# A change to a kernel

A Trainium2 kernel in Tile. Each change is traced through the code before it is run; then its result is given, and at the end why.

## The inputs

From the reference program:

~~~python
D_MODEL = 1024
BATCH = 1
SEQ = 512
DEPTH = 2
GRID_W = 64
CTX_LEN = 256
ROPE_DIM = 64
ROPE_BASE = 10000.0
EPS = 1e-6
HG_HEADS = 4
HG_DIM = 128
HG_W = HG_HEADS * HG_DIM
MLA_HEADS = 4
MLA_NOPE = 128
MLA_ROPE = ROPE_DIM
MLA_V = 128
MLA_Q_RANK = 384
MLA_KV_RANK = 256
DA_HEADS = 4
DA_DIM = ROPE_DIM
DA_V = 2 * DA_DIM
RT_HEADS = 4
RT_K = ROPE_DIM
RT_V = 128
MLP_HIDDEN = 4 * D_MODEL
CHUNK = 64
Q_BLOCK = 128
ADA_STD = 0.5
N_EVEN = (DEPTH + 1) // 2
N_ODD = DEPTH // 2
A_SPLITS = (HG_W, HG_W, HG_W, HG_W, HG_W, MLA_Q_RANK, MLA_KV_RANK, MLA_ROPE)
C_SPLITS = (DA_HEADS * 2 * DA_DIM, DA_HEADS * 2 * DA_DIM, DA_HEADS * DA_V,
            RT_HEADS * RT_K, RT_HEADS * RT_K, RT_HEADS * RT_V, RT_HEADS * RT_V)
A_IN = sum(A_SPLITS)
C_IN = sum(C_SPLITS)
MIX_W = HG_W + MLA_HEADS * MLA_V
kernel_name = "hybrid_hgrn2_mla_diffattn_retnet_dit"
~~~

The reference program's inputs, by name, type and shape:

~~~text
x: float32 [1, 512, 1024]
c: float32 [1, 1024]
ctx: float32 [1, 256, 1024]
c_ctx: float32 [1024]
ada_w: float32 [2, 1024, 6144]
ada_b: float32 [2, 6144]
norm_w: float32 [2, 2, 1024]
w_o: float32 [2, 1024, 1024]
mlp_w1: float32 [2, 1024, 4096]
mlp_w2: float32 [2, 4096, 1024]
a_w_in: float32 [1, 1024, 3264]
hg_lb: float32 [1, 2, 512]
hg_norm: float32 [1, 128]
mla_q_norm: float32 [1, 384]
mla_kv_norm: float32 [1, 256]
mla_w_uq: float32 [1, 384, 768]
mla_w_ukv: float32 [1, 256, 1024]
mla_qk_q: float32 [1, 192]
mla_qk_k: float32 [1, 192]
c_w_in: float32 [1, 1024, 3072]
da_lambda: float32 [1, 4, 64]
da_qk_q: float32 [1, 64]
da_qk_k: float32 [1, 64]
da_subln: float32 [1, 128]
rt_decay: float32 [1, 2, 4]
rt_norm: float32 [1, 128]
~~~

## The kernel

This version passes the check below. Parts that the changes do not touch are left out, as marked.

~~~python
import math
from contextlib import ExitStack
from itertools import islice
import numpy as np
import concourse.bass as bass
import concourse.tile as tile
from concourse import mybir
from concourse.masks import make_identity
from concourse._compat import with_exitstack
F32 = mybir.dt.float32
F32R = mybir.dt.float32r
I32 = mybir.dt.int32
U8 = mybir.dt.uint8
AF = mybir.ActivationFunctionType
ALU = mybir.AluOpType
AX = mybir.AxisListType
P = 128
D = 1024
KT = 8
NC = 256
NL = 512
T = NC + NL
NT = T // P
LAT, CTX, ONE, TWO = range(4)
BOTH = (CTX, LAT)
ONLY = (LAT,)
HALVES = (ONE, TWO)
SIZE = {CTX: NC, LAT: NL, ONE: NC, TWO: NC}
TILES = {CTX: (0, 1), LAT: (2, 3, 4, 5), ONE: (2, 3), TWO: (4, 5)}
MOD = {CTX: slice(1, 2), LAT: slice(0, 1), ONE: slice(0, 1), TWO: slice(0, 1)}
EPS = 1e-6
LAM_INIT = 0.8 - 0.6 * math.exp(-0.3)
SHUF = [(i + 16) % 32 for i in range(32)]
PACE = math.inf, 4.5
RATIO0, RATIO1, RATIO2 = 1.1, 1.6, 1.2
FILL0, FILL1 = 12, 6
NLAST, NFIRST = (2, 3), (3, 2)
T1 = "mm", "st"
BANKS = {"mm": 2, "sc": 2, "tr": 1, "st": 1, "pv": 1, "ad": 1}
PASSES = ((0, 0), (0, 1), (1, 0))
def seg_of(i):
    return (CTX, i) if i < 2 else (LAT, i - 2)
def chain(*gens):
    for g in gens:
        yield from g
def steps(items):
    for cost, fn in items:
        fn()
        yield cost
class Duo:
    def __init__(self, t):
        self.t = t
    def at(self, j, s):
        if s in HALVES:
            return self.t[LAT][:, j, (s - ONE) * NC:(s - ONE + 1) * NC]
        return self.t[s][:, j, :]
    def tok(self, j, i):
        s, k = seg_of(i)
        return self.t[s][:, j, k * P:(k + 1) * P]
class Plane:
    def __init__(self, duo, j):
        self.duo, self.j = duo, j
    def at(self, s):
        return self.duo.at(self.j, s)
    def tok(self, i):
        return self.duo.tok(self.j, i)
class Kernel:
    def __init__(self, ctx, tc, a):
        self.tc, self.nc, self.a = tc, tc.nc, a
        ec = ctx.enter_context
        self.cp = ec(tc.tile_pool(name="const", bufs=1))
        self.wp = ec(tc.tile_pool(name="weights", bufs=1))
        self.tp = ec(tc.tile_pool(name="work", bufs=1))
        self.sp = ec(tc.tile_pool(name="small", bufs=1))
        self.pp = ec(tc.tile_pool(name="psum", bufs=1, space=bass.MemoryType.PSUM))
        self.dp = ec(tc.tile_pool(name="dram", bufs=1, space=bass.MemoryType.DRAM))
        self.n, self.side = 0, 1
        self.clock, self.pace, self.background = 0.0, PACE[0], iter(())
    def uid(self, s):
        self.n += 1
        return f"{s}_{self.n}"
    def ps(self, tag="mm"):
        return self.pp.tile([P, 512], F32, tag=tag, name=self.uid(tag), bufs=BANKS[tag])
    def side_ps(self):
        return self.ps("tr" if self.side == 0 else "st")
    def lat(self, dt=F32, shape=(P, 2, NL)):
        return self.tp.tile(list(shape), dt, tag="lat", name=self.uid("lat"), bufs=20)
    def cx(self, dt=F32, shape=(P, 2, NC)):
        return self.tp.tile(list(shape), dt, tag="ctx", name=self.uid("ctx"), bufs=20)
    def pieces(self, dt=F32):
        return self.wp.tile([P, 2, 512], dt, tag="ast", name=self.uid("ast"), bufs=5)
    def tmp(self, n=NL, dt=F32):
        if self.side == 0:
            return self.ptile(n)
        tag, bufs = ("tmp", 4) if n > NC else ("tmpc", 4)
        return self.tp.tile([P, n], dt, tag=tag, name=self.uid(tag), bufs=bufs)
    def ptile(self, n=NL):
        return self.tp.tile([P, NL], F32, tag="p", name=self.uid("p"), bufs=9)[:, :n]
    def duo(self, dt=F32, segs=BOTH):
        t = {}
        if CTX in segs:
            t[CTX] = self.cx(dt)
        t[LAT] = self.lat(dt)
        return Duo(t)
    def small(self, cols, tag=None, bufs=24, dt=F32):
        tag = tag or f"sm{self.side}"
        shape = [P, cols] if isinstance(cols, int) else [P] + list(cols)
        return self.sp.tile(shape, dt, tag=tag, name=self.uid(tag), bufs=bufs)
    def tick(self, cost):
        self.clock += cost
        while self.clock >= self.pace:
            self.clock -= self.pace
            next(self.background, None)
    def run(self, gen):
        for c in gen:
            self.tick(c)
    def step(self, gen, side):
        self.side = side
        c = next(gen, None)
        self.side = 1
        return c
    def mix(self, main, fill, ratio):
        done = [0.0, 0.0]
        gens = [iter(main), iter(fill)]
        while gens[0] is not None or gens[1] is not None:
            i = 0 if gens[1] is None or (gens[0] is not None and done[0] * ratio <= done[1]) else 1
            c = self.step(gens[i], i)
            if c is None:
                gens[i] = None
            else:
                done[i] += c
                yield c
    def weave(self, main, fill, ratio):
        self.run(self.mix(main, fill, ratio))
    def braid(self, main, fill, ratio):
        gens, done, wait, seen = [iter(main), iter(fill)], [0.0, 0.0], [None, None], set()
        while gens[0] is not None or gens[1] is not None:
            free = [gens[i] is not None and (wait[i] is None or wait[i] in seen) for i in range(2)]
            assert any(free)
            i = 0 if free[0] and (not free[1] or done[0] * ratio <= done[1]) else 1
            c = self.step(gens[i], i)
            if c is None:
                gens[i] = None
            elif isinstance(c, tuple):
                if c[0] == "set":
                    seen.add(c[1])
                else:
                    wait[i] = c[1]
            else:
                done[i] += c
                self.tick(c)
    def load(self, name, shape, dt=F32):
        t = self.cp.tile(list(shape), dt, tag=name, name=name)
        self.nc.sync.dma_start(t, self.a[name])
        return t
    def constants(self):
        nc, cp = self.nc, self.cp
        self.cmod = self.load("cmod", (P, 2, KT))
        self.ident = cp.tile([P, P], F32, tag="ident", name="ident")
        make_identity(nc, self.ident)
        self.ones = cp.tile([P, 32], F32, tag="ones", name="ones")
        nc.vector.memset(self.ones, 1.0)
        self.half = cp.tile([P, 32], F32, tag="half", name="half")
# ... lines 164 to 166 left out
        self.pick = cp.tile([P, 2, 32], F32, tag="pick", name="pick")
# ... lines 168 to 172 left out
    def constants2(self):
        self.cos = self.load("cos", (P, NL))
        self.sin = self.load("sin", (P, NL))
        m = self.tmp(NC)[:, :160]
        self.nc.sync.dma_start(m, self.a["masks"])
        self.masks = self.cp.tile([P, 5, 32], U8, tag="masks", name="masks")
        self.nc.vector.tensor_copy(self.masks.rearrange("p a b -> p (a b)"), m)
        self.pv = self.load("pvec", (P, 20))
        self.lbr = self.load("hg_lb", (P, 8))
    def stage(self, src):
        t = self.wp.tile([P, 512], F32, tag="wst", name=self.uid("wst"), bufs=3)
        self.nc.sync.dma_start(t[:, :src.shape[-1]], src)
        return t[:, :src.shape[-1]]
    def weight(self, src, n=P):
        nc, cols = self.nc, src.shape[-1]
        per = 512 // n
        pieces = {}
        def get(part, k):
            c = k // per
            if c not in pieces:
                w = min(512, cols - c * 512)
                st = self.stage(src[:, c * 512:c * 512 + w])
                hi = self.wp.tile([P, 512], F32R, tag="whi", name=self.uid("whi"), bufs=6)
                lo = self.wp.tile([P, 512], F32R, tag="wlo", name=self.uid("wlo"), bufs=6)
                nc.scalar.copy(hi[:, :w], st)
                (nc.gpsimd if n == P else nc.vector).tensor_sub(lo[:, :w], st, hi[:, :w].bitcast(F32))
                pieces[c] = (hi, lo)
            return pieces[c][part][:, (k % per) * n:(k % per + 1) * n]
        return get
    def preload(self, *ws):
        for w in ws:
            w(0, 0)
            w(0, 4)
        return ws
    def linear(self, w, xs, segs, evac, cut=None):
        nk = len(xs)
        for s in segs:
            o = self.ps()[:, :SIZE[s]]
            for k in range(nk):
                if k == cut:
                    yield k * 3 * SIZE[s] / 2400
                for j, (wp, xp) in enumerate(PASSES):
                    self.nc.tensor.matmul(o, lhsT=w(wp, k), rhs=xs[k].at(xp, s),
                                          start=(k == 0 and j == 0), stop=(k == nk - 1 and j == 2))
            evac(s, o)
            yield (nk - (cut or 0)) * 3 * SIZE[s] / 2400
    def linears(self, items, xs, segs, ready):
        nk = len(xs)
        for s in segs:
# ... lines 222 to 233 left out
            yield len(items) * nk * 3 * SIZE[s] / 2400
    def token_major(self, w, xs, n, evac, ready=None, lead=0):
        nk = len(xs)
        outs = {}
        if ready is not None:
            next(ready)
        for k in range(nk + lead):
            if ready is not None and k in (lead - 1, lead):
                next(ready)
            cost = 0.0
            for i, tag in zip(range(NT), ("sc", "sc", "tr", "pv", "ad", "mm")):
                kk = k if i < 2 else k - lead
                if not 0 <= kk < nk:
                    continue
                if kk == 0:
                    outs[i] = self.ps(tag)[:, :n]
                for j, (wp, xp) in enumerate(PASSES):
                    self.nc.tensor.matmul(outs[i], lhsT=xs[kk].tok(xp, i), rhs=w(wp, kk),
                                          start=(kk == 0 and j == 0), stop=(kk == nk - 1 and j == 2))
                cost += 3 * n / 2400
            if k < nk + lead - 1:
                yield cost
        for i in range(NT):
            evac(i, outs[i])
        yield cost
    def token_pairs(self, w, xs, evac):
        nk = len(xs)
        for p in range(NT // 2):
            o = self.ps()
            for c in range(2):
                for k in range(nk):
                    for j, (wp, xp) in enumerate(PASSES):
                        self.nc.tensor.matmul(o[:, c * NC:(c + 1) * NC], lhsT=xs[k].tok(xp, 2 * p + c), rhs=w(wp, k),
                                              start=(k == 0 and j == 0), stop=(k == nk - 1 and j == 2))
                if c == 0:
                    yield nk * 3 * NC / 2400
            evac(p, o)
            yield nk * 3 * NC / 2400
    def split(self, hi, lo, src):
        self.nc.scalar.copy(hi, src)
        self.nc.vector.tensor_sub(lo, src, hi.bitcast(F32))
    def split_scaled(self, hi, lo, src, w):
        self.nc.scalar.activation(hi, src, AF.Identity, scale=w)
        self.nc.vector.scalar_tensor_tensor(lo, src, w, hi.bitcast(F32), op0=ALU.mult, op1=ALU.subtract)
# ... lines 278 to 305 left out
    def rstd(self, st, n, eps=EPS, epscol=None):
        m = self.small(tuple(st.shape[1:]))
        if epscol is None:
            self.nc.vector.tensor_scalar(m, st, 1.0 / n, eps, op0=ALU.mult, op1=ALU.add)
        else:
            self.nc.vector.scalar_tensor_tensor(m, st, 1.0 / n, epscol, op0=ALU.mult, op1=ALU.add)
        if len(m.shape) > 2:
            m = m.rearrange("p a b -> p (a b)")
        return self.rsqrt(m, m.shape[1])
    def spread(self, cols, s, tag=None):
        o = self.ps(tag) if tag else self.side_ps()
        for k in range(len(TILES[s])):
            self.nc.tensor.transpose(o[:, k * P:(k + 1) * P], cols(k), self.ident)
        return o[:, :SIZE[s]]
    def rows(self, r, s, first=0, tag=None):
        return self.spread(lambda k: r[:, TILES[s][k] - first:TILES[s][k] - first + 1].to_broadcast([P, P]), s, tag)
    def add_square(self, acc, s, x, first):
        if first:
            acc[s] = self.tmp(SIZE[s])
            self.nc.scalar.activation(acc[s], x, AF.Square)
        else:
            sq = self.tmp(SIZE[s])
            self.nc.scalar.activation(sq, x, AF.Square)
            self.nc.vector.tensor_add(acc[s], acc[s], sq)
    def norm_sums(self, acc, segs):
        return self.rstd(self.stats(acc, segs), D), TILES[segs[0]][0]
    def norm_apply(self, h, x, A, sh, s, bc, ks=range(KT)):
        nc = self.nc
        for k in ks:
            t = self.tmp(SIZE[s])
            hi, lo = h[k].at(0, s), h[k].at(1, s)
            nc.vector.scalar_tensor_tensor(t, x[k].at(s), A[:, k, MOD[s]], bc, op0=ALU.mult, op1=ALU.mult)
            nc.scalar.activation(hi, t, AF.Identity, bias=sh[:, k, MOD[s]])
            nc.vector.scalar_tensor_tensor(lo, t, sh[:, k, MOD[s]], hi.bitcast(F32), op0=ALU.add, op1=ALU.subtract)
    def norm(self, x, A, sh, bc):
        h = [self.duo(F32R, tuple(bc) if CTX in bc else ONLY) for _ in range(KT)]
        def gen():
            first, second = bc
            self.norm_apply(h, x, A, sh, first, bc[first]())
            yield
            o = bc[second]()
            yield
            self.norm_apply(h, x, A, sh, second, o)
            yield
        return h, gen()
    def last_linears(self, items, segs, acc, tag, tag2):
        first, second = segs
        for w, xs, ev in items:
            self.run(self.linear(w, xs, (first,), ev))
        for i, (w, xs, ev) in enumerate(items):
# ... lines 356 to 363 left out
    def ada_setup(self):
        nc = self.nc
        s = self.small((2, KT))
        nc.scalar.activation(s, self.cmod, AF.Sigmoid)
        self.cc = self.cp.tile([P, KT, 32], F32, tag="cc", name="cc")
        nc.vector.memset(self.cc, 0.0)
        for r in range(2):
            nc.vector.tensor_mul(self.cc[:, :, r], self.cmod[:, r, :], s[:, r, :])
        self.mod = [self.cp.tile([P, 48, 2], F32, tag=f"mod{l}", name=f"mod{l}") for l in range(2)]
        self.A = [[self.cp.tile([P, KT, 2], F32, tag=f"A{l}{n}", name=f"A{l}{n}") for n in range(2)] for l in range(2)]
    def ada_out(self, l, firsts, n, o, pin=lambda ins: ins):
        nc = self.nc
        tr = self.tmp()[:, :32 * n * len(firsts)]
# ... lines 377 to 387 left out
    def ada_load(self, c):
        tiles = []
        for i in range(4):
            w = self.pieces() if c == 3 and i else self.lat()
            self.nc.sync.dma_start(w.rearrange("p a b -> p (a b)"), self.a["ada_w0"][c, i])
            tiles.append(w.rearrange("p a (g n) -> p a g n", g=4))
        return tiles
    def ada_first(self, c, tiles):
        o = self.ps()[:, :P]
        for k in range(KT):
            for g in range(4):
                self.nc.tensor.matmul(o[32 * g:32 * g + 32, :], lhsT=self.cc[:, k, :], rhs=tiles[k // 2][:, k % 2, g, :],
                                      start=(k == 0), stop=(k == KT - 1), tile_position=(0, 32 * g))
            if k % 2:
                yield 0.6
        self.ada_out(0, (2 * c, 8 + 2 * c), 2, o)
    def ada_sums(self):
        nc, pin = self.nc, self.tc.keep_in_program_order
        src = [(rnd, k, j) for rnd in range(3, 6) for k in range(KT) for j in range(2)]
        tiles = []
        def load():
            if src:
                rnd, k, j = src.pop(0)
                tiles.append(self.pieces())
                nc.sync.dma_start(tiles[-1].rearrange("p a b -> p (a b)"), self.a["ada_w"][rnd - 1, k, j])
# ... lines 413 to 433 left out
            o = self.ps("ad")
# ... lines 435 to 445 left out
        src = [(rnd, k) for rnd in range(1, 3) for k in range(KT)]
        tiles, o = [], None
# ... lines 448 to 458 left out
                    o = self.ps("ad")
# ... lines 460 to 464 left out
    def hg_bounds(self):
        nc = self.nc
        d, s = self.small(8), self.small(8)
        nc.vector.tensor_sub(d, self.lbr, self.lbr)
        nc.scalar.activation(d, d, AF.Exp)
        nc.vector.reciprocal(s, d)
        nc.vector.tensor_mul(d, d, s)
        self.lb = self.cp.tile([P, 8], F32, tag="lb", name="lb")
        nc.vector.tensor_sub(self.lb, d, d)
        self.oml = self.cp.tile([P, 8], F32, tag="oml", name="oml")
        nc.vector.tensor_scalar(self.oml, self.lb, -1.0, 1.0, op0=ALU.mult, op1=ALU.add)
    def silu_gate(self, w, h, segs, out, norm_col):
        nc = self.nc
        def ev(s, z):
            sg = self.tmp(SIZE[s])
            nc.scalar.activation(sg, z, AF.Sigmoid)
            if norm_col is None:
                nc.vector.tensor_mul(out(s), z, sg)
            else:
                nc.vector.scalar_tensor_tensor(out(s), z, norm_col, sg, op0=ALU.mult, op1=ALU.mult)
        return self.linear(w, h, segs, ev)
    def gated_out(self, o, G, s, out):
        nc = self.nc
        f = TILES[s][0]
        sq, t = self.tmp(SIZE[s]), self.tmp(SIZE[s])
        nc.scalar.activation(sq, o, AF.Square)
        nc.vector.tensor_mul(t, o, G)
        r = self.rstd(self.stats({s: sq}, (s,)), P)
        yield 2.5
        nc.vector.tensor_mul(out, t, self.rows(r, s, f))
    @staticmethod
    def view(t, off, dims):
        return bass.AP(t.tensor, t[:].offset + off, [list(t[:].ap[0])] + [list(x) for x in dims])
    def level(self, o, kx, qx, w=32, flip=0):
        for c in range(NT):
            for g in range(0, P, w):
                self.nc.tensor.matmul(o[g:g + w, c * w:(c + 1) * w], lhsT=kx(c, g), rhs=qx(c, g ^ w if flip else g),
                                      start=True, stop=True, tile_position=(0, g))
        return o.rearrange("p (c j) -> p c j", j=w)
# ... lines 504 to 507 left out
                o, c = self.ps("sc" if self.side == 0 else "st"), 0
# ... lines 509 to 516 left out
    def hg_proj(self, hd, h, st):
        nc = self.nc
        a = self.a["w_in0"]
        FF, KK = st["FF"], st["KK"] = self.duo(), self.duo()
        for d in range(2):
            i = 4 * d + hd
            def ev(s, z):
                f, k = FF.at(d, s), KK.at(d, s)
                nc.scalar.activation(f, z, AF.Sigmoid)
                nc.scalar.activation(k, z, AF.Sigmoid, scale=-1.0)
                nc.vector.tensor_scalar(f, f, self.oml[:, i:i + 1], self.lb[:, i:i + 1], op0=ALU.mult, op1=ALU.add)
                nc.vector.tensor_scalar(k, k, self.oml[:, i:i + 1], None, op0=ALU.mult)
            yield from self.linear(self.weight(a[4 + 4 * d + hd]), h, BOTH, ev)
        QQ = st["QQ"] = self.duo()
        st["A"] = self.lat(shape=(P, 8, P))
        G = self.cx(shape=(P, NL))
        st["G"] = {LAT: G, CTX: st["A"][:, NT:, :].rearrange("p a b -> p (a b)")}
        def ev(s, z):
            q, k0 = self.tmp(SIZE[s]), self.tmp(SIZE[s])
            nc.scalar.activation(k0, z, AF.Sigmoid)
            nc.vector.tensor_mul(q, z, k0)
            for d in range(2):
                nc.vector.tensor_mul(QQ.at(d, s), q, FF.at(1 - d, s))
            nc.gpsimd.tensor_add(k0, KK.at(0, s), KK.at(1, s))
            st["diag", s] = k0, q
        yield from self.linear(self.weight(a[hd]), h, BOTH, ev)
    def hg_gate(self, hd, h, st):
        return self.silu_gate(self.weight(self.a["w_in0"][12 + hd]), h, BOTH, lambda s: st["G"][s], self.pv[:, 0:1])
    def hg_levels(self, st):
        nc, view = self.nc, self.view
        FF, KK, QQ, A = (st[x] for x in ("FF", "KK", "QQ", "A"))
        U = {CTX: self.cx(), LAT: self.lat()}
        def slices(t, w=32):
            def get(c, g):
                s, k = seg_of(c)
                return t[s][:, k * P + g:k * P + g + w]
            return get
# ... lines 554 to 561 left out
        for lv in range(7):
# ... lines 563 to 565 left out
            for s in BOTH:
                n = SIZE[s]
                nch = n // P
                Q, K = QQ.t[s], KK.t[s]
# ... lines 570 to 585 left out
            def evac(o, lv=lv, w=w):
                if lv < 5:
                    nc.vector.copy_predicated(near, self.masks[:, lv, :].unsqueeze(1).to_broadcast([P, NT, 32]), o)
                    return
                for g in range(0, P, w):
                    f = g ^ w
                    nc.scalar.copy(A[g:g + w, :NT, f:f + w], o[g:g + w])
# ... lines 593 to 598 left out
        KX = st["KX"] = Duo(U)
# ... lines 600 to 607 left out
    def hg_tail(self, hd, st, v, out):
# ... lines 609 to 611 left out
        S = {}
# ... lines 613 to 644 left out
    def rope(self, x):
        nc = self.nc
        a, b = self.tmp(), self.tmp()
        nc.vector.stream_shuffle(a, x, SHUF)
        nc.vector.tensor_mul(b, a, self.sin)
        nc.vector.tensor_mul(a, x, self.cos)
        nc.vector.tensor_add(x, a, b)
    def softmax2(self, jobs, segs, sc):
        nc = self.nc
        nb = len(segs)
        mx, sm = self.small((nb, 2)), self.small((nb, 2))
        oc = self.ps("ad")
        tiles = [{CTX: oc[:, j * NC:(j + 1) * NC]} for j in range(2)]
        for s in segs:
            for j, (terms, qi) in enumerate(jobs):
                if s == LAT:
                    tiles[j][s] = self.ps("sc")
                n = len(terms)
                for i, (l, r) in enumerate(terms):
                    nc.tensor.matmul(tiles[j][s], lhsT=l(qi, s), rhs=r(s), start=(i == 0), stop=(i == n - 1))
                if s == LAT:
                    nc.vector.reduce_max(mx[:, nb - 1, j:j + 1], tiles[j][s], axis=AX.X)
# ... lines 667 to 672 left out
        else:
            m = mx[:, 0, :]
        nc.vector.scalar_tensor_tensor(neg, m, -1.0, sc, op0=ALU.mult, op1=ALU.mult)
        pc = self.ptile()
        p = [{CTX: pc[:, j * NC:(j + 1) * NC]} for j in range(2)]
        for j in range(2):
            for b, s in enumerate(segs):
                if s == LAT:
                    p[j][s] = self.ptile()
                nc.scalar.activation(p[j][s], tiles[j][s], AF.Exp, bias=neg[:, j:j + 1], scale=sc[:, j:j + 1],
                                     accum_out=sm[:, b, j:j + 1])
        if nb > 1:
# ... lines 685 to 688 left out
    def transpose_probs(self, p, segs):
        pt = []
        for s in segs:
            for g in range(0, len(TILES[s]), 2):
                o = self.ps("tr")
                for k in range(2):
                    for j in range(2):
                        self.nc.tensor.transpose(o[:, (2 * k + j) * P:(2 * k + j + 1) * P],
                                                 p[j][s][:, (g + k) * P:(g + k + 1) * P], self.ident)
                t = self.pieces(F32R)
                hi, lo = t[:, 0, :], t[:, 1, :]
                self.split(hi, lo, o)
                for k in range(2):
                    pt.append((hi[:, k * NC:(k + 1) * NC], lo[:, k * NC:(k + 1) * NC]))
        return pt
    def pv_mm(self, o, v, pt):
        nk = len(pt)
        for k in range(nk):
            for j, (x, z) in enumerate(PASSES):
                self.nc.tensor.matmul(o, lhsT=v(x, k), rhs=pt[k][z], start=(k == 0 and j == 0),
                                      stop=(k == nk - 1 and j == 2))
    def v_tiles(self, w, xs, *ready):
        g = [self.lat(F32R) for _ in range(NT)]
        gen = self.token_major(w, xs, 512, lambda i, o: self.split(g[i][:, 0, :], g[i][:, 1, :], o), *ready)
        return gen, lambda hd: (lambda part, i: g[i][:, part, hd * P:(hd + 1) * P])
    def rows_weight(self, src):
        return self.weight(src, 512)
    def mla_pre(self, h, st):
        nc, a = self.nc, self.a
        wi = a["w_in0"]
        def square_sum(acc, m, s, z):
            if m == 0:
                nc.scalar.activation(acc[s], z, AF.Square)
            else:
                sq = self.tmp(SIZE[s])
                nc.scalar.activation(sq, z, AF.Square)
                nc.vector.tensor_add(acc[s], acc[s], sq)
        ck, acc = self.duo(), {s: self.tmp(SIZE[s]) for s in BOTH}
        for m in range(2):
            def ev(s, z):
                nc.scalar.activation(ck.at(m, s), z, AF.Identity, scale=self.pv[:, 4 + m:5 + m])
                square_sum(acc, m, s, z)
            yield from self.linear(self.weight(wi[19 + m]), h, BOTH, ev)
        r = self.rstd(self.stats(acc, BOTH), 256)
        kr = st["kr"] = {s: self.tp.tile([P, SIZE[s]], F32, tag=f"kr{s}", name=f"kr{s}") for s in BOTH}
        sq = {s: self.tmp(SIZE[s]) for s in BOTH}
        def ev(s, z):
            nc.scalar.activation(kr[s], z, AF.Identity, scale=self.pv[:, 9:10])
            nc.scalar.activation(sq[s], z, AF.Square)
        yield from self.linear(self.weight(wi[21]), h, BOTH, ev)
        self.ekr = self.sp.tile([P, NT], F32, tag="ekr", name="ekr")
        nc.vector.tensor_scalar(self.ekr, self.stats(sq, BOTH, rows=64), 1.0 / 192, EPS,
                                op0=ALU.mult, op1=ALU.add)
        self.rope(kr[LAT])
        ckv = st["ckv"] = [self.duo(F32R) for _ in range(2)]
        for s in BOTH:
            bc = self.rows(r, s)
            for m in range(2):
                nc.vector.tensor_mul(ck.at(m, s), ck.at(m, s), bc)
                self.split(ckv[m].at(0, s), ckv[m].at(1, s), ck.at(m, s))
        acc = {s: self.tmp(SIZE[s]) for s in BOTH}
        cq = st["cq"] = []
# ... lines 751 to 753 left out
            def ev(s, z):
                self.split_scaled(cq[m].at(0, s), cq[m].at(1, s), z, w)
                square_sum(acc, m, s, z)
            yield from self.linear(self.weight(wi[16 + m]), h, BOTH, ev)
        self.ecq = self.sp.tile([P, NT], F32, tag="ecq", name="ecq")
        nc.vector.tensor_scalar(self.ecq, self.stats(acc, BOTH), EPS / 384, EPS * EPS,
                                op0=ALU.mult, op1=ALU.add)
    def mla_prep(self, hd, st):
        nc, a = self.nc, self.a
        cq, ckv, kr = st["cq"], st["ckv"], st["kr"]
        scale = (128 + 64) ** -0.5
        pr, hh = hd // 2, hd % 2
# ... lines 766 to 768 left out
        def ev(s, z):
            nc.scalar.activation(kw[s], z, AF.Identity, scale=self.pv[:, 8:9])
            nc.scalar.activation(sk[s], z, AF.Square)
        yield from self.linear(self.weight(a["w_uk"][hd]), ckv, BOTH, ev)
        rk = self.rstd(self.stats(sk, BOTH), 192, epscol=self.ekr)
        if hh == 0:
            qrp = self.duo(F32R)
            qr, sq = [{s: self.tmp(SIZE[s]) for s in BOTH} for _ in range(2)]
            def ev(s, z):
                nc.scalar.activation(qr[s], z, AF.Identity, scale=self.pv[:, 7:8])
                nc.scalar.activation(sq[s], z, AF.Square)
            yield from self.linear(self.weight(a["w_uq"][4 + pr]), cq, BOTH, ev)
            eq = self.small((NT, 2), tag="eq", bufs=2)
            nc.vector.scalar_tensor_tensor(
# ... lines 783 to 785 left out
            for s in BOTH:
                for c, b in enumerate(rows):
                    self.split(qrp.at(c, s)[b], qrp.at(c, s)[rows[1 - c]], qr[s][b])
            st["rope", pr] = (qrp, eq)
        else:
            yield 2.0
        qrp, eq = st["rope", pr]
        wk = {s: self.tmp(SIZE[s]) for s in BOTH}
        def ev(s, z):
            self.split_scaled(qn.at(0, s), qn.at(1, s), z, self.pv[:, 6:7])
            nc.scalar.activation(wk[s], z, AF.Square)
        yield from self.linear(self.weight(a["w_uq"][hd]), cq, BOTH, ev)
        for s in BOTH:
            bc = self.rows(rk, s)
            t = self.tmp(SIZE[s])
            nc.vector.tensor_mul(kw[s], kw[s], bc)
            nc.vector.tensor_mul(t, kr[s], bc)
            self.split(kp.at(0, s), kp.at(1, s), kw[s])
            self.split(krp.at(0, s), krp.at(1, s), t)
            yield 0.4
        rq = self.rstd(self.stats(wk, BOTH), 192, epscol=eq[:, :, hh])
        sc = self.small(NT, tag="sc", bufs=3)
        nc.vector.tensor_scalar(sc, rq, scale, None, op0=ALU.mult)
        st["qk", hd] = (qn, kp, qrp, krp, sc, self.small(NT, tag="rs", bufs=3))
        yield ("set", ("keys", hd))
        if hh == 0:
            vv = st["v", pr] = [self.lat(F32R, (P, 2, 2, 256)) for _ in range(3)]
            yield from self.token_pairs(self.weight(a["w_uv"][pr], 256), ckv, lambda j, o: self.split(
                vv[j][:, 0].rearrange("p a b -> p (a b)"), vv[j][:, 1].rearrange("p a b -> p (a b)"), o))
            yield ("set", ("values", pr))
        else:
            yield 2.0
    def mla_scores(self, hd, qi, ksegs, st, job):
        qn, kp, qrp, krp, sc, rs = st["qk", hd]
        terms = [(lambda q, s, i=i: qn.tok(i, q), lambda s, j=j: kp.at(j, s)) for i, j in PASSES]
        terms += [(lambda q, s: qrp.tok(hd % 2, q), lambda s, j=j: krp.at(j, s)) for j in range(2)]
        job["p"], tot = self.softmax2([(terms, qi), (terms, qi + 1)], ksegs, sc[:, qi:qi + 2])
        self.nc.vector.reciprocal(rs[:, qi:qi + 2], tot)
    def mla_values(self, hd, qi, ksegs, st, job, y):
        nc = self.nc
        rs, hh, vv = st["qk", hd][5], hd % 2, st["v", hd // 2]
        o = self.ps("pv")[:, :NC]
        self.pv_mm(o, lambda part, i: vv[i // 2][:, part, i % 2, hh * P:(hh + 1) * P], self.transpose_probs(job["p"], ksegs))
        b = self.ps("tr")
        for k in range(2):
            nc.tensor.transpose(b[:, k * P:(k + 1) * P], rs[:, qi + k:qi + k + 1].to_broadcast([P, P]), self.ident)
        bc = self.tmp(NC)
        nc.scalar.copy(bc, b[:, :NC])
        s, k = seg_of(qi)
        nc.vector.tensor_mul(y[hd].at(s)[:, k * P:(k + 2) * P], o, bc)
    def mla_jobs(self, hd, st, y):
        jobs = []
        for qi, ksegs, c in ((2, BOTH, 1.0), (4, BOTH, 1.0), (0, (CTX,), 0.33)):
            job = {}
            jobs.append(((3.9 * c, lambda qi=qi, ksegs=ksegs, job=job: self.mla_scores(hd, qi, ksegs, st, job)),
                         (3.3 * c, lambda qi=qi, ksegs=ksegs, job=job: self.mla_values(hd, qi, ksegs, st, job, y))))
        return jobs
    def da_lambda(self):
# ... lines 844 to 853 left out
        self.nlam = self.sp.tile([P, 1], F32, tag="nlam", name="nlam")
        nc.vector.tensor_scalar(self.nlam, d, -LAM_INIT, None, op0=ALU.add)
        self.subw = self.sp.tile([P, 1], F32, tag="subw", name="subw")
# ... lines 857 to 862 left out
        def ev(s, z):
            nc.scalar.activation(qw, z, AF.Identity, scale=self.pv[:, 10:11])
            nc.scalar.activation(sq, z, AF.Square)
# ... lines 866 to 871 left out
        sc = self.small(8, tag="sc", bufs=3)
        nc.vector.tensor_scalar(sc, rq, 64 ** -0.5, None, op0=ALU.mult)
        kw, sk = [{LAT: self.cx(shape=(P, NL)), CTX: self.tmp(NC)} for _ in range(2)]
        def ev(s, z):
            nc.scalar.activation(kw[s], z, AF.Identity, scale=self.pv[:, 11:12])
            nc.scalar.activation(sk[s], z, AF.Square)
# ... lines 878 to 898 left out
        qs, ks, kl, sc = st["qk", hd]
# ... lines 900 to 925 left out
    def da_jobs(self, hd, st, y):
        job = {}
        st["ecol", hd] = self.small(4, tag="ecol", bufs=2)
        sc = [(2.0, lambda qi=qi: self.da_scores(hd, qi, st, job)) for qi in TILES[LAT]]
        va = [(3.3, lambda qi=qi: self.da_values(hd, qi, st, job, y)) for qi in (2, 4)]
        return sc, va
    def rt_decay(self):
# ... lines 933 to 948 left out
        self.lg = self.sp.tile([P, 8], F32, tag="lg", name="lg")
        nc.vector.scalar_tensor_tensor(self.lg, s, -2.0, n, op0=ALU.mult, op1=ALU.subtract)
        self.nlg = self.sp.tile([P, 4], F32, tag="nlg", name="nlg")
        nc.vector.tensor_scalar(self.nlg, self.lg[:, 4:8], -1.0, None, op0=ALU.mult)
        self.off = self.sp.tile([P, 8], F32, tag="off", name="off")
        nc.vector.tensor_scalar(self.off[:, 0:4], self.lg[:, 0:4], 256.0, None, op0=ALU.mult)
        nc.vector.tensor_scalar(self.off[:, 4:8], self.lg[:, 4:8], 512.0, None, op0=ALU.mult)
    def rt_qk(self, pr, h, st):
        nc, a = self.nc, self.a
        rows = [slice(0, 64), slice(64, 128)]
        q, k = self.cx(shape=(P, NL)), {LAT: self.cx(shape=(P, NL)), CTX: self.tmp(NC)}
        qs, ql, ks = st["qk", pr] = self.lat(F32R), self.lat(F32R), self.duo(F32R)
        yield from self.linear(self.weight(a["w_in1"][8 + pr]), h, ONLY, lambda s, z: nc.scalar.copy(q, z))
        self.rope(q)
        for c, b in enumerate(rows):
            self.split(qs[b, c, :], ql[b, c, :], q[b])
            for t in (qs, ql):
                nc.gpsimd.tensor_copy(t[rows[1 - c], c, :], t[b, c, :])
        yield from self.linear(self.weight(a["w_in1"][10 + pr]), h, BOTH,
                               lambda s, z: nc.scalar.activation(k[s], z, AF.Identity, scale=64 ** -0.5))
        self.rope(k[LAT])
        for s in BOTH:
            for c, b in enumerate(rows):
                self.split(ks.at(c, s)[b], ks.at(c, s)[rows[1 - c]], k[s][b])
    def rt_gate(self, hd, h, st):
        G = st["G", hd] = self.cx(shape=(P, NL))
        return self.linear(self.weight(self.a["w_in1"][12 + hd]), h, ONLY, lambda s, z: self.nc.scalar.copy(G, z))
    def rt_silu(self, hd, st):
        nc, G, sg = self.nc, st["G", hd], self.tmp()
        nc.scalar.activation(sg, G, AF.Sigmoid)
        nc.vector.scalar_tensor_tensor(G, G, self.pv[:, 13:14], sg, op0=ALU.mult, op1=ALU.mult)
    def rt_table(self, hd, st):
        nc, rel = self.nc, st["rel"]
        lf, nlb = self.lg[:, hd:hd + 1], self.nlg[:, hd:hd + 1]
        E, e2, C = self.lat(shape=(P, 896)), self.lat(shape=(P, 896)), self.lat(shape=(P, 640))
        nc.scalar.activation(E, rel[1], AF.Exp, scale=lf)
        nc.scalar.activation(e2, rel[2], AF.Exp, scale=nlb)
        nc.gpsimd.tensor_mul(E, E, e2)
        nc.gpsimd.tensor_add(E[:, 384:512], E[:, 384:512], self.ident)
        nc.scalar.activation(C, rel[0][:, 256:], AF.Exp, scale=lf, bias=self.off[:, hd:hd + 1])
        e3 = self.lat(shape=(P, 640))
        nc.scalar.activation(e3, rel[0][:, 256:], AF.Exp, scale=nlb, bias=self.off[:, 4 + hd:5 + hd])
        nc.gpsimd.tensor_add(C, C, e3)
        st["E", hd] = (E, C)
    def rt_scores(self, hd, st):
        nc = self.nc
        E, C = st["E", hd]
        qs, ql, ks = st["qk", hd // 2]
        c = hd % 2
        pt = st["pt", hd] = []
        for i in range(NT):
            o = self.ps(("sc", "sc", "ad")[i % 3])
            nc.tensor.matmul(o, lhsT=ks.tok(c, i), rhs=qs[:, c, :], start=True, stop=False)
            nc.tensor.matmul(o, lhsT=ks.tok(c, i), rhs=ql[:, c, :], start=False, stop=True)
            w = C[:, 128 - 128 * i:] if i < 2 else E[:, 384 - 128 * (i - 2):]
            t = self.ptile()
            nc.vector.tensor_mul(t, o, w[:, :NL])
            hi, lo = self.cx(F32R, (P, NL)), self.cx(F32R, (P, NL))
            self.split(hi, lo, t)
            pt.append((hi, lo))
            yield 0.65
        if hd < 3:
            self.rt_table(hd + 1, st)
    def rt_values(self, hd, st, y):
        o = self.ps("pv")
        pt, v = st["pt", hd], st["rv"](hd)
        for k in range(NT):
            for j, (x, z) in enumerate(PASSES):
                self.nc.tensor.matmul(o, lhsT=v(x, k), rhs=pt[k][z], start=(k == 0 and j == 0),
                                      stop=(k == NT - 1 and j == 2))
            yield 0.65
        yield from self.gated_out(o, st["G", hd], LAT, y[hd].at(LAT))
        yield 0.4
    def parts(self, s, segs):
        return (s,) if CTX in segs or s != LAT else HALVES
    def proj_steps(self, l, half, y, x, segs, acc):
        ys = []
        for k in range(4):
            t = self.duo(F32R, segs)
            for s in segs:
                self.split(t.at(0, s), t.at(1, s), y[k].at(s))
            ys.append(t)
        y.clear()
        for m in range(KT):
            def ev(s, z, m=m):
                self.nc.vector.scalar_tensor_tensor(x[m].at(s), z, self.mod[l][:, 16 + m, MOD[s]], x[m].at(s),
                                                    op0=ALU.mult, op1=ALU.add)
                if half:
                    for t in self.parts(s, segs):
                        self.add_square(acc, t, x[m].at(t), m == 0)
            yield self.weight(self.a["w_o"][l, m][:, 512 * half:512 * half + 512]), ys, segs, ev
    def proj_first(self, *args):
        for z in self.proj_steps(*args):
            yield from self.linear(*z)
    def proj_last(self, l, y, x, segs):
        acc = {}
        gen = self.proj_steps(l, 1, y, x, segs, acc)
        for z in islice(gen, KT - NLAST[l]):
            self.run(self.linear(*z))
        return self.last_linears([(w, xs, ev) for w, xs, _, ev in gen], BOTH if CTX in segs else HALVES, acc, "ad", "tr")
    def mlp_first(self, l):
        return self.preload(*[self.weight(self.a["mlp_w1"][l, m]) for m in range(NFIRST[l])])
    def mlp(self, l, h, x, segs, first, ready, last=False):
        nc, tail, acc = self.nc, [], {}
        for b in range(4):
            hid = [self.duo(F32R, segs) for _ in range(8)]
            def up(m, w=None):
                def ev(s, z):
                    r = self.tmp(SIZE[s])
                    nc.scalar.activation(r, z, AF.Relu)
                    nc.vector.tensor_mul(r, z, r)
                    self.split(hid[m].at(0, s), hid[m].at(1, s), r)
                return w or self.weight(self.a["mlp_w1"][l, 8 * b + m]), ev
            if b == 3:
                self.run(self.background)
# ... lines 1064 to 1071 left out
                def ev(s, z, m=m):
                    nc.vector.scalar_tensor_tensor(x[m].at(s), z, self.mod[l][:, 40 + m, MOD[s]], x[m].at(s),
                                                   op0=ALU.mult, op1=ALU.add)
                    if b == 3 and not last:
                        self.add_square(acc, s, x[m].at(s), m == 0)
# ... lines 1077 to 1081 left out
        return self.last_linears(tail, segs, acc, *T1) if tail else None
    def load_x(self, src, segs=BOTH):
        x = []
        for k in range(0, KT, 2):
            t = self.duo(segs=segs)
            x += [Plane(t, 0), Plane(t, 1)]
            for s in segs:
                self.nc.sync.dma_start(t.t[s], src[s][k:k + 2].rearrange("c p n -> p c n"))
        return x
    def pairs(self, segs, n=KT):
        y = []
        for k in range(n):
            if k % 2 == 0:
                t = self.duo(segs=segs)
            y.append(Plane(t, k % 2))
        return y
    def main(self, out):
# ... lines 1099 to 1109 left out
        mm = lambda c: self.ada_first(c, loads.pop(c))
# ... lines 1111 to 1121 left out
        def v_out(i, o):
            if i % 2 == 0:
                vt[i // 2] = self.lat()
            nc.scalar.copy(vt[i // 2][:, i % 2, :], o)
# ... lines 1126 to 1146 left out
        for hd in range(1, 4):
# ... lines 1148 to 1150 left out
        st, xs = {}, []
        self.weave(self.hg_tail(3, hg[3], v, y[3]), self.mla_pre(h, st), 4.0)
        del h, hg, vt
        y2 = self.pairs(BOTH, 4)
        def attend():
            late = []
            for hd in range(4):
                yield ("wait", ("keys", hd))
                main, n = list(late), 2 + len(late)
                for sc, va in self.mla_jobs(hd, st, y2):
                    main = main[:-1] + [sc] + main[-1:] + [va] if main else [sc, va]
                late = main[-1:]
                yield from steps(main[:n])
                yield ("wait", ("values", hd // 2))
                yield from steps(main[n:-1])
                yield ("set", ("head", hd))
            yield from steps(late)
        def prepare():
            for hd in range(4):
                if hd > 1:
                    yield ("wait", ("head", hd - 2))
                yield from self.mla_prep(hd, st)
            for x in ("cq", "ckv", "kr"):
                del st[x]
            xs.extend(self.load_x(x_in))
            rest[:] = [self.proj_first(0, 0, y, xs, BOTH, None)]
            yield from islice(rest[0], FILL0)
# ... lines 1178 to 1185 left out
        bc = self.mlp(0, h, x, BOTH, first, ready)
        w = self.rows_weight(a["w_dv"])
        for k in range(4):
            w(0, k)
        h, ready = self.norm(x, self.A[1][0], self.mod[1][:, 0:8, :], bc)
        y = self.pairs(ONLY, 4)
        st = {}
        gen, st["v"] = self.v_tiles(w, h, ready, 3)
        for c in islice(gen, 4):
            pass
        xd = self.dp.tile([KT, P, NL], F32, tag="xd", name="xd")
        for k in range(0, KT, 2):
            nc.sync.dma_start(xd[k:k + 2].rearrange("c p n -> p c n"), x[k].duo.t[LAT])
        del x, xs
        self.weave(gen, self.da_prep(0, h, st), 1.0)
        self.da_lambda()
        self.rt_decay()
        rs = {}
        def attend():
            late = []
            for hd in range(4):
                yield ("wait", ("prep", hd))
                sc, va = self.da_jobs(hd, st, y)
                yield from steps(sc[:1] + late + sc[1:3] + va[:1] + sc[3:])
                yield ("set", ("head", hd))
                late = va[1:]
            yield from steps(late)
        def prepare():
            yield ("set", ("prep", 0))
            for hd in range(1, 4):
                if hd > 1:
                    yield ("wait", ("head", hd - 2))
                yield from self.da_prep(hd, h, st)
                yield ("set", ("prep", hd))
                yield from self.rt_gate(hd - 1, h, rs)
            yield ("wait", ("head", 2))
            yield from self.rt_gate(3, h, rs)
            for pr in range(2):
                yield from self.rt_qk(pr, h, rs)
        self.braid(attend(), prepare(), RATIO1)
        for hd in range(4):
            self.rt_silu(hd, rs)
        rs["rel"] = [self.lat(shape=(P, 896)) for _ in range(3)]
        for i, t in enumerate(rs["rel"]):
            nc.sync.dma_start(t, a["reltab"][i])
        self.rt_table(0, rs)
        gen, rs["rv"] = self.v_tiles(self.rows_weight(a["w_rv"]), h)
        self.run(gen)
        del h, st
        y2 = self.pairs(ONLY, 4)
        self.run(self.rt_scores(0, rs))
        for hd in range(2):
            self.weave(self.rt_scores(hd + 1, rs), self.rt_values(hd, rs, y2), 1.4)
        del rs["rel"]
        x = self.load_x({LAT: xd}, ONLY)
        first = self.proj_first(1, 0, y, x, ONLY, None)
        self.weave(chain(self.mix(self.rt_scores(3, rs), self.rt_values(2, rs, y2), 1.4), self.rt_values(3, rs, y2)),
                   islice(first, FILL1), RATIO2)
        self.run(first)
        bc = self.proj_last(1, y2, x, ONLY)
        first = self.mlp_first(1)
        h, ready = self.norm(x, self.A[1][1], self.mod[1][:, 24:32, :], bc)
        self.mlp(1, h, x, ONLY, first, ready, True)
        for k in range(KT):
            nc.sync.dma_start(out[k], x[k].at(LAT))
@with_exitstack
def tile_kernel(ctx: ExitStack, tc: tile.TileContext, aps, out):
    k = Kernel(ctx, tc, aps)
    k.main(out)
def _chunks(w):
    k, n = w.shape
    return np.ascontiguousarray(
        w.reshape(k // P, P, n // P, P).transpose(2, 1, 0, 3).reshape(n // P, P, k))
def _rows(w):
    k, n = w.shape
    return np.ascontiguousarray(w.reshape(k // P, P, n).transpose(1, 0, 2).reshape(P, k // P * n))
def _tables():
    rows = NL // 64
    row = np.repeat(np.arange(rows, dtype=np.float32), 64)
    col = np.tile(np.arange(64, dtype=np.float32), rows)
# ... lines 1266 to 1269 left out
    cos = np.tile(np.cos(ang), (2, 1)).astype(np.float32)
    sin = np.tile(np.sin(ang) * sgn, (2, 1)).astype(np.float32)
    i = np.arange(P)
    masks = np.stack([((i[:, None] % 32 >> l) ^ (i[None, :] >> l)) == 1 for l in range(5)], axis=1)
    masks = masks[:, :, :32].reshape(P, 160).astype(np.float32)
    rel = (np.arange(896) - 384)[None, :].astype(np.float32) - i[:, None].astype(np.float32)
    return {"cos": cos, "sin": sin, "masks": masks, "reltab": np.stack([rel, np.maximum(rel, 0), np.minimum(rel, 0)])}
def _layout(i):
    i = {k: np.asarray(v) for k, v in i.items()}
    f = {}
    f["x"] = np.ascontiguousarray(i["x"][0].T).reshape(KT, P, NL)
    f["ctx"] = np.ascontiguousarray(i["ctx"][0].T).reshape(KT, P, NC)
    f["cmod"] = np.ascontiguousarray(np.stack([i["c"][0], i["c_ctx"]]).reshape(2, KT, P).transpose(2, 0, 1))
    aw = i["ada_w"].reshape(2, KT, P, 3, 16, 4, 32).transpose(0, 3, 1, 2, 5, 4, 6).reshape(6, KT, P, 4, 16, 32)
    f["ada_w0"] = np.ascontiguousarray(
# ... lines 1285 to 1290 left out
    kr = w[:, 3200:3264]
    f["w_in0"] = _chunks(np.concatenate([w[:, :1536], w[:, 2048:3200], kr, kr], axis=1))
    f["w_hv"] = _rows(w[:, 1536:2048])
    uq = i["mla_w_uq"][0].reshape(384, 4, 192)
    f["w_uq"] = _chunks(np.concatenate([uq[:, :, :128].reshape(384, 512), uq[:, :, 128:].reshape(384, 256)], axis=1))
    ukv = i["mla_w_ukv"][0].reshape(256, 4, 256)
    f["w_uk"] = _chunks(ukv[:, :, :128].reshape(256, 512))
    uv = ukv[:, :, 128:].reshape(256, 512)
    f["w_uv"] = np.stack([_rows(uv[:, :256]), _rows(uv[:, 256:])])
    w = i["c_w_in"][0]
    f["w_in1"] = _chunks(np.concatenate([w[:, :1024], w[:, 1536:2048], w[:, 2560:]], axis=1))
    f["w_dv"] = _rows(w[:, 1024:1536])
    f["w_rv"] = _rows(w[:, 2048:2560])
    f["w_o"] = np.stack([_chunks(i["w_o"][l]) for l in range(2)])
    f["mlp_w1"] = np.stack([_chunks(i["mlp_w1"][l]) for l in range(2)])
    f["mlp_w2"] = np.stack([np.stack([_chunks(i["mlp_w2"][l][1024 * b:1024 * b + 1024]) for b in range(4)])
                            for l in range(2)])
    f["hg_lb"] = np.ascontiguousarray(i["hg_lb"][0].reshape(8, P).T)
    pv = np.zeros((P, 20), np.float32)
    pv[:, 0] = i["hg_norm"][0]
    pv[:, 1:4] = i["mla_q_norm"][0].reshape(3, P).T
    pv[:, 4:6] = i["mla_kv_norm"][0].reshape(2, P).T
    pv[:, 6], pv[:, 7] = i["mla_qk_q"][0][:128], np.tile(i["mla_qk_q"][0][128:], 2)
    pv[:, 8], pv[:, 9] = i["mla_qk_k"][0][:128], np.tile(i["mla_qk_k"][0][128:], 2)
    pv[:, 10], pv[:, 11] = np.tile(i["da_qk_q"][0], 2), np.tile(i["da_qk_k"][0], 2)
# ... lines 1316 to 1321 left out
def kernel(**inputs):
# ... lines 1323 to 1326 left out
    for name, a in _layout(inputs).items():
        arrays[f"in_{name}_dram"] = a
        aps[name] = nc.dram_tensor(f"in_{name}_dram", a.shape, mybir.dt.from_np(a.dtype), kind="ExternalInput").ap()
    out = nc.dram_tensor("out_0_dram", (KT, P, NL), F32, kind="ExternalOutput").ap()
# ... lines 1331 to 1336 left out
~~~

## The check

Each version is built for the chip and then run in the instruction-level simulator with its race detector on. The run must end, and the outputs must be finite and agree with the reference within bounds. A version can fail by a data race, a semaphore race, a deadlock, NaN or inf, wrong values, a read of memory that it has not written, or a refusal by the build. The simulator fills memory that was never written with NaN and refuses most reads of bytes that still belong to an earlier tile. Tile gives a tile its slot at its first write; tiles of one tag take their slots in the order in which the code first writes them, while other ready work may be reordered; a deadlock over slots is found when the kernel is built.

## Change 1, to the kernel above

~~~diff
--- before.py
+++ after.py
@@ -707,6 +707,10 @@
             for j, (x, z) in enumerate(PASSES):
                 self.nc.tensor.matmul(o, lhsT=v(x, k), rhs=pt[k][z], start=(k == 0 and j == 0),
                                       stop=(k == nk - 1 and j == 2))
+    def pair_values(self, pr, src, xs, st):
+        vv = st["v", pr] = [self.lat(F32R, (P, 2, 2, 256)) for _ in range(3)]
+        return self.token_pairs(self.weight(src[pr], 256), xs, lambda j, o: self.split(
+            vv[j][:, 0].rearrange("p a b -> p (a b)"), vv[j][:, 1].rearrange("p a b -> p (a b)"), o))
     def v_tiles(self, w, xs, *ready):
         g = [self.lat(F32R) for _ in range(NT)]
         gen = self.token_major(w, xs, 512, lambda i, o: self.split(g[i][:, 0, :], g[i][:, 1, :], o), *ready)
@@ -809,9 +813,7 @@
         st["qk", hd] = (qn, kp, qrp, krp, sc, self.small(NT, tag="rs", bufs=3))
         yield ("set", ("keys", hd))
         if hh == 0:
-            vv = st["v", pr] = [self.lat(F32R, (P, 2, 2, 256)) for _ in range(3)]
-            yield from self.token_pairs(self.weight(a["w_uv"][pr], 256), ckv, lambda j, o: self.split(
-                vv[j][:, 0].rearrange("p a b -> p (a b)"), vv[j][:, 1].rearrange("p a b -> p (a b)"), o))
+            yield from self.pair_values(pr, a["w_uv"], ckv, st)
             yield ("set", ("values", pr))
         else:
             yield 2.0
@@ -1004,17 +1006,18 @@
             t = self.ptile()
             nc.vector.tensor_mul(t, o, w[:, :NL])
             hi, lo = self.cx(F32R, (P, NL)), self.cx(F32R, (P, NL))
-            self.split(hi, lo, t)
+            nc.scalar.copy(hi, t)
+            (nc.gpsimd if i % 2 else nc.vector).tensor_sub(lo, t, hi.bitcast(F32))
             pt.append((hi, lo))
             yield 0.65
         if hd < 3:
             self.rt_table(hd + 1, st)
     def rt_values(self, hd, st, y):
         o = self.ps("pv")
-        pt, v = st["pt", hd], st["rv"](hd)
+        pt, vv, hh = st["pt", hd], st["v", hd // 2], hd % 2
         for k in range(NT):
             for j, (x, z) in enumerate(PASSES):
-                self.nc.tensor.matmul(o, lhsT=v(x, k), rhs=pt[k][z], start=(k == 0 and j == 0),
+                self.nc.tensor.matmul(o, lhsT=vv[k // 2][:, x, k % 2, hh * P:(hh + 1) * P], rhs=pt[k][z], start=(k == 0 and j == 0),
                                       stop=(k == NT - 1 and j == 2))
             yield 0.65
         yield from self.gated_out(o, st["G", hd], LAT, y[hd].at(LAT))
@@ -1229,13 +1232,12 @@
         for i, t in enumerate(rs["rel"]):
             nc.sync.dma_start(t, a["reltab"][i])
         self.rt_table(0, rs)
-        gen, rs["rv"] = self.v_tiles(self.rows_weight(a["w_rv"]), h)
-        self.run(gen)
+        y2 = self.pairs(ONLY, 4)
+        self.weave(self.rt_scores(0, rs), self.pair_values(0, a["w_rv"], h, rs), 4.5)
+        both = self.mix(self.rt_scores(1, rs), self.rt_values(0, rs, y2), 1.4)
+        self.weave(both, self.pair_values(1, a["w_rv"], h, rs), 1.9)
         del h, st
-        y2 = self.pairs(ONLY, 4)
-        self.run(self.rt_scores(0, rs))
-        for hd in range(2):
-            self.weave(self.rt_scores(hd + 1, rs), self.rt_values(hd, rs, y2), 1.4)
+        self.weave(self.rt_scores(2, rs), self.rt_values(1, rs, y2), 1.4)
         del rs["rel"]
         x = self.load_x({LAT: xd}, ONLY)
         first = self.proj_first(1, 0, y, x, ONLY, None)
@@ -1300,7 +1302,7 @@
     w = i["c_w_in"][0]
     f["w_in1"] = _chunks(np.concatenate([w[:, :1024], w[:, 1536:2048], w[:, 2560:]], axis=1))
     f["w_dv"] = _rows(w[:, 1024:1536])
-    f["w_rv"] = _rows(w[:, 2048:2560])
+    f["w_rv"] = np.stack([_rows(w[:, 2048:2304]), _rows(w[:, 2304:2560])])
     f["w_o"] = np.stack([_chunks(i["w_o"][l]) for l in range(2)])
     f["mlp_w1"] = np.stack([_chunks(i["mlp_w1"][l]) for l in range(2)])
     f["mlp_w2"] = np.stack([np.stack([_chunks(i["mlp_w2"][l][1024 * b:1024 * b + 1024]) for b in range(4)])
~~~

### Trace

1. The hunks, in order.
 a. New method `pair_values`: declares three `lat` tiles, stages `src[pr]` with n = 256, and returns `token_pairs`, which uses PSUM tag `mm`.
 b. `mla_prep` calls it in place of the inline lines.
 c. `rt_scores`: the subtraction for `lo` goes to gpsimd for odd i, to vector for even i; tags `p` and `ctx`.
 d. `rt_values`: `lhsT` comes from `st["v", hd // 2]` instead of `st["rv"](hd)`.
 e. `main`: the full `v_tiles` run after `rt_table(0, rs)` goes; two `pair_values` are woven with scores and values; `y2` is declared earlier, `del h` comes later.
 f. `_layout`: `w_rv` becomes a stack of two.

2. Hunk b: is anything altered for MLA? The old text declared `vv`, built `self.weight(a["w_uv"][pr], 256)` and split into `vv[j][:, 0]` and `vv[j][:, 1]`. The method does the same with `src[pr]`, and `yield from` runs the generator before `("set", ("values", pr))`. It is equivalent.

3. Hunk f with `weight`. `_rows(w[:, 2048:2304])` has k = 1024, n = 256, so its shape is [128, 2048], and the stack is [2, 128, 2048]. In `weight`, `per = 512 // 256 = 2`, so k = 0, 1 use piece 0, k = 6, 7 use piece 3, and columns end at 2048. Four hi and four lo pieces stay live through all three p trips, against `bufs=6`. For n = 256 the subtraction runs on vector. Shapes and indices agree.

4. Hunk d. `token_pairs` puts token tile 2p + c in columns c * 256 of its bank, and the split flattens (a b) into `vv[p][:, part, c, :]`. `rt_values` reads `vv[k // 2][:, x, k % 2, hh * P:(hh + 1) * P]`: k = 0 gives vv[0], c = 0; k = 3 gives vv[1], c = 1; k = 5 gives vv[2], c = 1. Head 3 takes pair 1, columns 128 to 256. Head 0's values run in the second weave, after the first weave completed pair 0; head 2's run later than pair 1. Names and order hold.

5. Hunk c. `t` is a `ptile` in SBUF, `hi` and `lo` are `ctx` tiles in SBUF, so gpsimd touches no PSUM, which the Trainium skill's PSUM page forbids to it. `weight` already issues a gpsimd `tensor_sub` of fp32 minus bitcast F32R into an F32R tile. The dependency on the scalar copy is traced by Tile, so nothing is unordered.

6. PSUM in the new weaves. Scores take `sc`, `sc`, `ad`; values take `pv` and, inside `gated_out`, `side_ps` (`st` at side 1); `token_pairs` takes `mm` with two banks. The tag of `stats` is left out. On the printed tags no bank is asked for twice by interleaved groups. Within one `mm` bank, column c = 1 begins after the c = 0 group has ended, so clearing its written bits harms no open sum.

7. Hunk e, the `lat` tag, with `bufs=20`. Which `lat` tiles are live when `rt_table(0, rs)` begins?
 - `h`: `norm` builds 8 duos, each with one LAT tile: 8, and `h` is still read by both `pair_values` calls.
 - `y = self.pairs(ONLY, 4)`: 2, read later by `proj_first(1, 0, y, ...)`.
 - `rt_qk` for pr = 0, 1: `self.lat(F32R), self.lat(F32R), self.duo(F32R)`, 3 each: 6, read by scores.
 - `rs["rel"]`: 3, read by the tables of heads 1 to 3.
 The sum is 8 + 2 + 6 + 3 = 19.

8. Then `rt_table` writes in this order: E by `activation(E, rel[1], ...)` takes slot 20. `activation(e2, rel[2], ...)` is tile 21 and must wait for one of the twenty to be released. How did the version before get past this? `token_major` accumulated all six tiles in `sc, sc, tr, pv, ad, mm` and only then called `evac`, so every read of `h` finished without needing a `lat` slot. That released 8 slots, which e2, C, e3 and the six value tiles then used, in tag order. The count therefore agrees with the passing code.

9. Can any of the twenty be released in the new version?
 - E: its last readers are `rt_scores(0)` at i = 2 to 5; first `gpsimd.tensor_mul(E, E, e2)` needs e2.
 - `rel`: still read by `rt_table(1)` and later, after scores of head 0.
 - `qk` of pr 0 and 1: last read in scores 1 and 3. Scores 0 at i = 0 multiplies by C, which is first written after e2.
 - `y`: last read in the projection.
 - `h`: read by `pair_values(0)` and by `pair_values(1)`.

10. Can the `h` reads finish ahead by reordering? `token_pairs` p = 0 fills `mm` bank 0 from tiles 0 and 1, p = 1 fills bank 1 from tiles 2 and 3. For p = 2 the tag needs a bank again, so the evacuation of p = 0 must be done. That evacuation is `self.split(vv[0]...)`, whose first write needs a `lat` slot, and it comes after e2, C and e3 in the tag's order. The LAT part of every `h[k]` is still to be read by p = 2 (tiles 4 and 5) and by pair 1. So no `h` slot frees: e2 waits for `h`, `h` waits for p = 2, p = 2 waits for `vv[0]`, and `vv[0]` waits behind e2.

11. Does any left-out line free a slot? `da_prep` and `da_values` are partly unseen, but they could only hold more `lat` tiles; the 19 counted come from printed declarations and later printed reads. Ignoring tag order would not help either, since `vv[0]` too would need a twenty-first slot.

12. The indices, layout and engine choices close. The slot cycle on `lat` holds on every schedule and is met when the kernel is scheduled, before any value is computed. The forecast is a deadlock: `rt_table(0)`'s e2 never gets a slot because `h` now outlives it through evacuations that themselves need `lat` slots.

Verdict before the run: it deadlocks (chance of passing: 4 in 100).

### Result

The version deadlocked.

~~~text
DeadlockException: Deadlock detected!
Tile whi_2724_14426 (needed by I-14428, InstTensorCopy from kernel.py::197) is waiting for a slot of tag 'whi' of pool 'weights' (bufs=6); all of that tag's slots are held by whi_2672_14157, whi_2675_14169, whi_2678_14181, whi_2681_14193, whi_2718_14402, whi_2721_14414.
Tile wst_2823_14859 (needed by I-14860, InstDMACopy from kernel.py::184) is waiting for a slot of tag 'wst' of pool 'weights' (bufs=3); all of that tag's slots are held by wst_2723_14424, wst_2726_14436, wst_2814_14823.
Tile lat_2658_14130 (needed by I-14133, InstActivation from kernel.py::987) is waiting for a slot of tag 'lat' of pool 'work' (bufs=20); all of that tag's slots are held by lat_2016_11469, lat_2018_11471, lat_2020_11473, lat_2022_11475, lat_2024_11477, lat_2026_11479, lat_2028_11481, lat_2030_11483, lat_2031_11484, lat_2032_11485, lat_2540_13615, lat_2541_13616, lat_2543_13618, lat_2601_13871, lat_2602_13872, lat_2604_13874, lat_2654_14123, lat_2655_14124, lat_2656_14125, lat_2657_14129.
Tile sc_2692_14298 (needed by I-14299, InstMatmult from kernel.py::1003) is waiting for a slot of tag 'sc' of pool 'psum' (bufs=2); all of that tag's slots are held by sc_2666_14145, sc_2683_14229.
Tile mm_2696_14307 (needed by I-14308, InstMatmult from kernel.py::266) is waiting for a slot of tag 'mm' of pool 'psum' (bufs=2); all of that tag's slots are held by mm_2670_14154, mm_2687_14238.
Tile ad_2701_14367 (needed by I-14368, InstMatmult from kernel.py::1003) is waiting for a slot of tag 'ad' of pool 'psum' (bufs=1); all of that tag's slots are held by ad_2688_14263.
If the tiles on a line above must be live at the same time, raise bufs= for their tag or give some of them another tag.
  line 1333, in kernel: with tile.TileContext(nc) as tc:
~~~

## Trying a fix

Steps 7 to 10 found it. `lat_2658` is `e2`, refused all 20 slots: eight for `h`, two for `y`, six for `qk`, three for `rel`, and `lat_2657` for `E`. The `mm` line is token pair 2 behind `vv[0]`. The repair tried here needs four value slots beside `h`; the idle 4 KiB `ast` tag can hold `rel`, `E` and `C`.

~~~diff
--- before.py
+++ after.py
@@ -983,5 +983,6 @@
         nc, rel = self.nc, st["rel"]
         lf, nlb = self.lg[:, hd:hd + 1], self.nlg[:, hd:hd + 1]
-        E, e2, C = self.lat(shape=(P, 896)), self.lat(shape=(P, 896)), self.lat(shape=(P, 640))
+        E, C = [self.pieces().rearrange("p a b -> p (a b)")[:, :n] for n in (896, 640)]
+        e2 = self.lat(shape=(P, 896))
         nc.scalar.activation(E, rel[1], AF.Exp, scale=lf)
         nc.scalar.activation(e2, rel[2], AF.Exp, scale=nlb)
@@ -1229,5 +1230,5 @@
         for hd in range(4):
             self.rt_silu(hd, rs)
-        rs["rel"] = [self.lat(shape=(P, 896)) for _ in range(3)]
+        rs["rel"] = [self.pieces().rearrange("p a b -> p (a b)")[:, :896] for _ in range(3)]
         for i, t in enumerate(rs["rel"]):
             nc.sync.dma_start(t, a["reltab"][i])
~~~

`ast` holds three `rel`, `E` and `C`: five of five. `lat` holds 16, plus three first-pair values, plus `vv[0]` of the second: exactly 20, after which `h` goes. The risk is `ctx`: 14 held plus 12 for head 0 exceed 20, so its fourth score tile waits for slots, which the second pair's context matmuls can free. Those need only first-pair evacuations, and the next table's temporaries clear before the second `vv[0]`. No space is added, but there is no slack. Chance of passing: 80 in 100.

The patched version passed the check.

The pass confirms that the slots suffice with both value projections still woven, so the patch cures the fault for the check; the patched version was not run on a chip. It gives up part of the table overlap: the next head's `E` must wait for the current `C` or `E`. "Those need only first-pair evacuations" is too narrow: the matmuls also need second-pair weight pieces. That `ast` is idle rests partly on left-out lines.

## Why change 1 failed

The count decides it: 19 `lat` tiles are held before `E`, and `h` cannot go until four value tiles have slots. The check's rule, slots given at first write and in code order within a tag, fixes where it stops. A tile that waits for a slot also holds back every later tile of its tag, and an evacuation among those can keep alive the inputs that its loop still has to read.

In the starting kernel `token_major` read all of `h` into six PSUM tiles before any evacuation, which freed `h` for `e2`.

On a chip. The build stops while the instructions are being ordered, so no program exists and nothing reaches a chip.

The trace in hindsight. No run contradicts the forecast. Steps 7 to 10 decided it, and they hold against the held list. Step 11 set the partly left-out `da_prep` and `da_values` aside; the message settles that no other `lat` tile was held. The patched version keeps the rest of the change, the `gpsimd` subtraction in `rt_scores`, the pair layout of `w_rv` and both weaves included, and passes with them together.

To carry over. When a change replaces a loop that reads all its inputs into PSUM before evacuating with one that evacuates in between, count the slots of the shared tag at that point, and check that each evacuation that must be done before the loop can read the rest of its inputs gets its slot without waiting for those inputs to be released.
